# A change to a kernel

A Trainium2 kernel in Tile. Each change is traced through the code before it is run; then its result is given, and at the end why.

## The inputs

From the reference program:

~~~python
D_MODEL = 1024
BATCH = 1
SEQ = 256
DEPTH = 2
SGU_CHUNK = 128
SGU_GROUPS = 4
SGU_WIDTH = 512
SGU_GROUP_W = SGU_WIDTH // SGU_GROUPS
SSM_WIDTH = 512
SSM_GROUP = 16
SSM_GROUPS = SSM_WIDTH // SSM_GROUP
SSM_STATE = 64
DT_MIN = 0.001
DT_MAX = 0.1
ATT_HEADS = 8
HEAD_DIM = 64
ATT_WIDTH = ATT_HEADS * HEAD_DIM
MOBA_BLOCK = 256
MOBA_TOPK = 3
Q_CHUNK = 128
N_BRANCH = 3
IN_COLS = 2 * SGU_WIDTH + SSM_WIDTH + 3 * ATT_WIDTH + N_BRANCH * D_MODEL
D_FF = -(-8 * D_MODEL // (3 * 256)) * 256
DN_ALPHA = (2 * DEPTH) ** 0.25
DN_BETA = (8 * DEPTH) ** -0.25
LN_EPS = 1e-5
NEG_INF = -1e30
kernel_name = "gated_hybrid_gmlp_s5_moba_deepnorm"
~~~

The reference program's inputs, by name, type and shape:

~~~text
x: float32 [1, 256, 1024]
w_in: float32 [2, 1024, 6144]
sgu_ln_g: float32 [2, 512]
sgu_ln_b: float32 [2, 512]
sgu_w: float32 [2, 4, 128, 128]
sgu_b: float32 [2, 4, 128]
ssm_lambda_re: float32 [2, 32, 64]
ssm_lambda_im: float32 [2, 32, 64]
ssm_log_dt: float32 [2, 32]
ssm_b_re: float32 [2, 32, 64, 16]
ssm_b_im: float32 [2, 32, 64, 16]
ssm_c_re: float32 [2, 32, 16, 64]
ssm_c_im: float32 [2, 32, 16, 64]
ssm_d: float32 [2, 512]
glu_w: float32 [2, 512, 512]
glu_b: float32 [2, 512]
w_branch_a: float32 [2, 512, 1024]
w_branch_b: float32 [2, 512, 1024]
w_branch_c: float32 [2, 512, 1024]
w_out: float32 [2, 1024, 1024]
ln1_g: float32 [2, 1024]
ln1_b: float32 [2, 1024]
ffn_w1: float32 [2, 1024, 2816]
ffn_w3: float32 [2, 1024, 2816]
ffn_w2: float32 [2, 2816, 1024]
ln2_g: float32 [2, 1024]
ln2_b: float32 [2, 1024]
~~~

## The kernel

This version passes the check below. Parts that the changes do not touch are left out, as marked.

~~~python
import math
from contextlib import ExitStack
import concourse.bass as bass
import concourse.tile as tile
from concourse import mybir
from concourse._compat import with_exitstack
from concourse.masks import make_identity
F32 = mybir.dt.float32
F32R = mybir.dt.float32r
I32 = mybir.dt.int32
AF = mybir.ActivationFunctionType
OP = mybir.AluOpType
AX = mybir.AxisListType
P = 128
D = 1024
S = 256
DEPTH = 2
KD = D // P
FFT = 22
ALPHA = (2 * DEPTH) ** 0.25
EPS = 1e-5
GC = 0.044715
# ... lines 23 to 32 stand in the diff
    plan += [("in_as", 2560, q) for q in range(4)]
    plan += [("in_as", 1024, q) for q in range(4)]
    plan += [("in_as", 512, q) for q in range(4)]
    plan += [("in_ws", P * m, 0) for m in range(4)]
    plan += [("in_ws", 2048 + P * m, 0) for m in range(4)]
    plan += [("in_ws", 1536 + P * m, 0) for m in range(4)]
    for b in (0, 2):
        if b == 2:
# ... lines 41 to 50 left out
    done = 0
    for i in range(9):
        m = 4 + 2 * i
        plan += [("w1", m, 0), ("w1", m + 1, 0), ("w3", m, 0), ("w3", m + 1, 0)]
        plan += [("w2", kk, 0) for kk in range(done, done + W2_STEP[i])]
        done += W2_STEP[i]
    plan += [("w2", kk, 0) for kk in range(done, FFT)]
# ... lines 58 to 60 left out
class Weights:
    def __init__(self, nc, pool, wts):
        self.nc, self.pool, self.wts = nc, pool, wts
        self.n = DEPTH * NPC
        self.raw, self.split = {}, {}
        self.nr = self.ns = self.at = self.fin = 0
    def load(self, upto):
        while self.nr < min(upto, self.n):
            t = self.pool.tile([P, 1024], F32, tag="raw", name=f"raw{self.nr}", bufs=RAW)
# ... lines 70 to 73 left out
    def parts(self, i):
        return [slice(0, 512), slice(512, 1024)] if i == 0 else [slice(0, 1024)]
    def advance(self):
        nc = self.nc
        while self.ns < min(self.at + LOOK, self.fin + NSP, self.n):
# ... lines 79 to 83 left out
            for p in self.parts(i):
                nc.scalar.activation(hi[:, p], t[:, p], AF.Copy)
                nc.vector.tensor_tensor(lo[:, p], t[:, p], hi[:, p].bitcast(F32), OP.subtract)
            self.split[i] = (hi, lo)
            self.ns += 1
            self.load(i + 1 + RAW)
# ... lines 90 to 94 left out
    def finish(self):
        self.fin += 1
        self.advance()
class Flow:
    def __init__(self):
        self.pos, self.n, self.events = 0.0, 0, []
    def at(self, t, f):
        self.events.append((t, self.n, f))
        self.n += 1
    def after(self, d, f):
        self.at(self.pos + d, f)
    def tick(self, d=0.5):
        self.pos += d
        while True:
            due = [e for e in self.events if e[0] <= self.pos + 1e-9]
            if not due:
                return
            e = min(due, key=lambda e: e[:2])
            self.events.remove(e)
            e[2]()
@with_exitstack
def tile_hybrid_trunk(ctx: ExitStack, tc: tile.TileContext, x, xt, wts, prm, sbc, sgw, sgb, lng, sgl, out):
    nc = tc.nc
    V, A, G, T_ = nc.vector, nc.scalar, nc.gpsimd, nc.tensor
    cp = ctx.enter_context(tc.tile_pool(name="cp", bufs=1))
    wp = ctx.enter_context(tc.tile_pool(name="wp", bufs=1))
    sp = ctx.enter_context(tc.tile_pool(name="sp", bufs=1))
    psum = ctx.enter_context(tc.tile_pool(name="psum", bufs=1, space=bass.MemoryType.PSUM))
    ctx.enter_context(tc.manual_schedule())
    def work(tag, shape=(P, 512), name=None, bufs=2):
        return sp.tile(list(shape), F32, tag=tag, name=name or tag, bufs=bufs)
    banks = list(range(8))
    def bank(name):
        n = banks.pop(0)
        return psum.tile([P, 512], F32, tag=f"b{n}", name=name), lambda: banks.append(n)
    W = Weights(nc, wp, wts)
    fl = Flow()
    tick, after = fl.tick, fl.after
    prs = sp.tile([P, 56 * DEPTH], F32, tag="as", name="prs", bufs=3)
    xT = cp.tile([P, 2, KD, S], F32R, name="xT")
    xres = [None, None]
    ident = cp.tile([P, P], F32, name="ident")
    dist = cp.tile([P, 384], F32, name="dist")
    mhalf = cp.tile([P, 1], F32, name="mhalf")
    xtmp = [sp.tile([P, 1024], F32, tag=n, name=f"xt{t}") for t, n in enumerate(("kT", "qT"))]
    def load_xt(t, h):
        nc.sync.dma_start(xtmp[t][:, 512 * h:512 * h + 512], xt[t][:, 512 * h:512 * h + 512])
    load_xt(0, 0)
    W.load(1)
    load_xt(1, 0)
    nc.sync.dma_start(prs, prm)
    W.load(2)
    load_xt(0, 1)
    load_xt(1, 1)
    W.load(RAW)
    def split_x(src, t, k0, n=4):
        hi = xT[:, 0, k0:k0 + n, t * P:(t + 1) * P]
        A.activation(hi, src, AF.Copy)
        V.tensor_tensor(xT[:, 1, k0:k0 + n, t * P:(t + 1) * P], src, hi.bitcast(F32), OP.subtract)
    def x_first(t, h):
        split_x(xtmp[t].rearrange("p (k s) -> p k s", k=8)[:, 4 * h:4 * h + 4, :], t, 4 * h)
    wz = work("gq", (P, S), name="wz", bufs=3)
    V.memset(wz, 0.0)
    wb, wdone = bank("warm")
    for n in range(17):
        T_.matmul(wb[:, 0:S], wz[:, 0:P].bitcast(F32R), wz.bitcast(F32R), start=True, stop=True, skip_group_check=True)
    wdone()
    make_identity(nc, ident)
    G.iota(dist[:, 0:128], pattern=[[-1, 128]], base=0, channel_multiplier=1, allow_small_or_imprecise_dtypes=True)
    G.iota(dist[:, 128:384], pattern=[[-1, 256]], base=128, channel_multiplier=1, allow_small_or_imprecise_dtypes=True)
    G.affine_select(dist[:, 0:128], dist[:, 0:128], pattern=[[-1, 128]], compare_op=OP.is_ge, fill=BIG,
                    base=0, channel_multiplier=1)
    G.affine_select(dist[:, 128:384], dist[:, 128:384], pattern=[[-1, 256]], compare_op=OP.is_ge, fill=BIG,
                    base=128, channel_multiplier=1)
    G.memset(mhalf, -0.5)
    qsc = cp.tile([P, 4], F32, name="qsc")
    for h in range(8):
        G.memset(qsc[64 * (h % 2):64 * (h % 2) + 64, h // 2:h // 2 + 1], -0.125 * 2.0 ** (h + 1))
    NS = DEPTH * 16
    par = {n: cp.tile([P, NS], F32, name="par_" + n) for n in ("r", "c", "s", "cr", "ci", "r8", "c8", "s8")}
    d_half = cp.tile([P, 4 * DEPTH], F32, name="d_half")
    gb_half = cp.tile([P, 4 * DEPTH], F32, name="gb_half")
    ops = []
    def ssm_params():
        lre, lim, ldt = prs[:, 0:NS], prs[:, NS:2 * NS], prs[:, 2 * NS:3 * NS]
        scr = work("gq", name="scr", bufs=3)
# ... lines 181 to 190 left out
        ta, tb, td, te, dt, th, em, sn, cn, ua, ub = (free.pop() for _ in range(11))
# ... lines 192 to 263 left out
    def run_ops(n):
        for f in ops[:n]:
            f()
        del ops[:n]
    def mm(o, l, r, start, stop):
        T_.matmul(o, l, r, start=start, stop=stop, skip_group_check=True)
# ... lines 270 to 274 left out
    def act_mm(what, lhs, ktiles, evac, name, ev=1.0):
        npc = ktiles // 2
        outs, pcs = [None, None], []
        def go(q, t):
# ... lines 279 to 294 left out
    def act_stationary(what, lhs, ktiles, evac, name="pa", ev=1.0, mid=None):
        go = act_mm(what, lhs, ktiles, evac, name, ev)
# ... lines 297 to 301 left out
    def tile_by_tile(go, hooks={}):
# ... lines 303 to 318 left out
        b, done = bank(name)
# ... lines 320 to 328 left out
        A.activation(q, src, AF.Square, scale=math.sqrt(GC * (4 if half else 1)))
# ... lines 330 to 349 left out
    def ln_half(t, h, ps):
        c = slice(512 * h, 512 * h + 512)
        if h == 0:
            lns[t] = sp.tile([P, 2, 6], F32, tag="bst4", name="bst4", bufs=2)
        V.scalar_tensor_tensor(xres[t][:, c], xres[t][:, c], ALPHA, ps, OP.mult, OP.add)
        V.bn_stats(lns[t][:, h, :], xres[t][:, c])
    def ln_last(t, gb):
# ... lines 357 to 371 left out
        cs = [slice(512 * h, 512 * h + 512) for h in range(2)]
        for c in cs:
            V.scalar_tensor_tensor(y[:, c], y[:, c], mu, gb[0][:, c], OP.subtract, OP.mult)
        for n, c in enumerate(cs):
            V.scalar_tensor_tensor(y[:, c], y[:, c], rs, gb[1][:, c], OP.mult, OP.add)
            (nc.sync, nc.scalar)[n % 2].dma_start(outs[t][:, c], y[:, c])
    def ln_fin(t, gb, store=None):
        y = xres[t]
        mu, rs = rstd_of(lns.pop(t), EPS)
        for h in range(2):
            c = slice(512 * h, 512 * h + 512)
            V.scalar_tensor_tensor(y[:, c], y[:, c], mu, gb[0][:, c], OP.subtract, OP.mult)
            V.scalar_tensor_tensor(y[:, c], y[:, c], rs, gb[1][:, c], OP.mult, OP.add)
            if store is not None:
                nc.sync.dma_start(store[t][:, c], y[:, c])
    def tr4(src, name):
        b, done = bank(name)
        b = b.rearrange("p (k s) -> p k s", k=4)
        for k in range(4):
            T_.transpose(b[:, k, :], src[:, P * k:P * k + P], ident)
        return b, done
    def x_transpose(t, h):
        b, done = tr4(xres[t][:, 512 * h:512 * h + 512], "xtp")
        split_x(b, t, 4 * h)
        done()
    def split(hi, lo, src, scale=None):
        if scale is None:
            A.activation(hi, src, AF.Copy)
            V.tensor_tensor(lo, src, hi.bitcast(F32), OP.subtract)
        else:
            A.activation(hi, src, AF.Copy, scale=scale)
            V.scalar_tensor_tensor(lo, src, scale, hi.bitcast(F32), OP.mult, OP.subtract)
    def bcast(dst, src, n):
        nc.sync.dma_start(dst, bass.AP(tensor=src.tensor, offset=src.offset, ap=[[0, P], [1, n]]))
    def br_tiles(name):
        return [sp.tile([P, 4, S], F32R, tag="br" + s, name=name + s, bufs=2) for s in "hl"]
    def ssm_load(l):
        bst = work("tg", name="bst", bufs=TGB).rearrange("p (c i h) -> p c i h", c=2, i=16)
        nc.sync.dma_start(bst.rearrange("p c i h -> p (c i h)"), sbc[l, 0])
        cst = work("tg", name="cst", bufs=TGB).rearrange("p (c i h) -> p c i h", c=2, i=16)
        nc.sync.dma_start(cst.rearrange("p c i h -> p (c i h)"), sbc[l, 1])
        return bst, cst
    def doubling(E, view, tm, n, m_end):
        todo = []
        def step(m):
            k = min(m, m_end - m)
# ... lines 418 to 424 stand in the diff
            E.tensor_tensor(nw[:, 1], nw[:, 1], u[:, 0], OP.add)
        m = 1
        while m < m_end:
# ... lines 428 to 482 stand in the diff
            b = b.rearrange("p (i c m) -> p i c m", i=2, c=2)
            for k in range(2):
                for i in range(2):
                    T_.transpose(b[:, i, k], o[k][:, i].rearrange("p t c -> p (t c)"), ident)
# ... lines 487 to 497 stand in the diff
            for n in range(16):
# ... lines 499 to 509 stand in the diff
                done()
                for j in range(4):
                    V.scalar_tensor_tensor(kk[:, 0:16, j], diag, d_half[:, 4 * l + j:4 * l + j + 1], kk[:, 0:16, j],
                                           OP.mult, OP.add)
                kd = k_dram.rearrange("h (g r) -> g h r", g=8)
                for g in range(8):
                    nc.sync.dma_start(kd[g], kk[16 * g:16 * g + 16].rearrange("p m j -> p (m j)"))
            after(1.0, f)
# ... lines 518 to 537 stand in the diff
    k_dram = dram.tile([16, 32 * P], F32, name="kd")
    keep = [dram.tile([P, D], F32, name=f"keep{t}") for t in range(2)]
    outs = [out[t * P:(t + 1) * P] for t in range(2)]
    tab = cp.tile([P, 2, 16 * NCH], F32, name="tab")
    tabv = tab.rearrange("p c (i n) -> p c i n", i=16)
    dec = cp.tile([P, 16 * NCH], F32, name="dec")
# ... lines 544 to 550 stand in the diff
    diag = cp.tile([P, 16], F32, name="diag")
    G.memset(lam[:, 0, :, 0:1], 1.0)
    G.memset(lam[:, 1, :, 0:1], 0.0)
# ... lines 554 to 560 stand in the diff
    x_first(1, 0)
    run_ops(8)
    W.at += 1
    W.advance()
    x_first(0, 1)
    run_ops(8)
# ... lines 567 to 573 stand in the diff
        def at(t, f):
            fl.at(base + t, f)
        sg = {}
        def load_sg():
            for n, src in (("g", sgl[l, 0]), ("b", sgl[l, 1]), ("s", sgb[l])):
                sg[n] = work("tg", name="sg_" + n, bufs=TGB)
                bcast(sg[n], src, 512)
            sg["w"] = sp.tile([P, 4, P], F32, tag="wtr", name="wtr")
            nc.sync.dma_start(sg["w"], sgw[l])
            after(2.0, lambda: G.affine_select(sg["w"], sg["w"], pattern=[[0, 4], [1, P]], compare_op=OP.is_ge,
# ... lines 584 to 586 left out
        vt = [sp.tile([P, 512], F32, tag=f"vt{t}", name=f"vt{t}") for t in range(2)]
        def v_evac(t, b, done):
            A.activation(vt[t], b, AF.Copy)
# ... lines 590 to 592 left out
        else:
            tile_by_tile(act_mm("in_as", x_lhs, KD, v_evac, "pv", 0.5),
                         {(3, 0): lambda: x_transpose(1, 0), (4 % 4, 4 // 4): lambda: x_transpose(1, 1)})
        ut = [sp.tile([P, 512], F32, tag="brh", name=f"ut{t}", bufs=2) for t in range(2)]
        def u_evac(t, b, done):
            A.activation(ut[t], b, AF.Copy)
            done()
            after(0.5, lambda: nc.sync.dma_start(u_dram[P * t:P * t + P, :], ut[t]))
        act_stationary("in_as", x_lhs, KD, u_evac, name="pu", ev=0.5)
        def by_chunk(d):
            return d.rearrange("(n t) (g r) -> g n t r", t=LC, g=4)
        xch = []
        def u_load():
            xch.append(sp.tile([P, LC, P], F32, tag="brl", name="xch", bufs=2))
            for g in range(4):
                nc.sync.dma_start(xch[0][32 * g:32 * g + 32], by_chunk(u_dram)[g])
        def u_order():
            x = sp.tile([P, 8, LC, 16], F32, tag="brl", name="xgr", bufs=2)
            for h in range(2):
                A.activation(x[:, 4 * h:4 * h + 4], xch[0][:, :, 64 * h:64 * h + 64]
                             .rearrange("p t (g c) -> p g t c", c=16), AF.Copy)
            xch.append(x)
        def u_turn(h):
            b, done = bank("utp")
            for k in range(4):
                gg = 4 * h + k
                T_.transpose(b[:, P * k:P * k + P], xch[1][:, gg].rearrange("p t c -> p (t c)"), ident)
# ... lines 620 to 625 left out
        ss = {}
        def s_in(h):
            b, done = bank("psi")
            bv = b.rearrange("p (j c m) -> p j c m", j=2, c=2)
            for j2 in range(2):
                for q in range(2):
                    for g in range(4):
                        j = 2 * h + j2
                        qs = slice(64 * q, 64 * q + 64)
                        T_.matmul(bv[32 * g:32 * g + 32, j2, :, qs], uch[:, 4 * q + j, g, :], bch[:, 4 * j + g, :, qs],
                                  start=j2 == 0 and q == 0, stop=True, skip_group_check=True,
                                  tile_position=(0, 32 * g))
            def f():
                s_ = work("sv", (P, 2, 2, P), name="ssb")
                A.activation(s_, bv, AF.Copy)
                done()
                ss["s", h] = s_
            after(0.5, f)
        def s_turn(h):
            s_ = ss.pop(("s", h))
            b, done = bank("pst")
            for k in range(2):
                for j2 in range(2):
                    T_.transpose(b[:, 256 * k + P * j2:256 * k + P * j2 + P], s_[:, j2, k], ident)
            ss["t", h] = b.rearrange("p (c m) -> p c m", c=2), done
        def rotate(src, h):
            a = sp.tile([P, 2, 2, 256], F32, tag="zf", name="rot")
            V.tensor_tensor(a, src.unsqueeze(1).to_broadcast([P, 2, 2, 256]),
                            tab[:, :, 256 * h:256 * h + 256].unsqueeze(2).to_broadcast([P, 2, 2, 256]), OP.mult)
            return a
        def s_demod(h):
            b, done = ss.pop(("t", h))
            a = rotate(b, h)
            done()
            v = ss["v", h] = work("sv", (P, 2, 256), name="vch")
            V.tensor_tensor(v[:, 0], a[:, 0, 0], a[:, 1, 1], OP.add)
            V.tensor_tensor(v[:, 1], a[:, 0, 1], a[:, 1, 0], OP.subtract)
        def s_scan(h, c):
            v = ss["v", h]
            if c == 0:
                ss["w", h] = work("sg", (P, 2, 256), name="wch", bufs=1)
            V.tensor_tensor_scan(ss["w", h][:, c], dec[:, 256 * h:256 * h + 256], v[:, c], 0.0, OP.mult, OP.add)
        def s_mod(h):
            if h == 0:
                for c in range(2):
                    ss["S", c] = sp.tile([P, 16, NCH + 1], F32, tag="ss", name="sst", bufs=2)
                    G.memset(ss["S", c][:, :, 0:1], 0.0)
            a = rotate(ss["w", h], h)
            o = [ss["S", c][:, 8 * h:8 * h + 8, 1:] for c in range(2)]
            av = a.rearrange("p k c (i n) -> p k c i n", i=8)
            V.tensor_tensor(o[0], av[:, 0, 0], av[:, 1, 1], OP.subtract)
            V.tensor_tensor(o[1], av[:, 0, 1], av[:, 1, 0], OP.add)
        def y_own():
            for q in range(2):
                b, done = bank(f"pyc{q}")
                ss["y", q] = b.rearrange("p (t j c) -> p t j c", t=LC, j=4), b, done
                for j in range(4):
                    for g in range(4):
                        T_.matmul(ss["y", q][0][32 * g:32 * g + 32, :, j], uch[:, 4 * q + j, g, :],
                                  tchv[:, 2 * g + q, :, j], start=j == 0, stop=False, skip_group_check=True,
                                  tile_position=(0, 32 * g))
        def y_past(h):
            for j in (2 * h, 2 * h + 1):
                for c in range(2):
                    for g in range(4):
# ... lines 691 to 697 stand in the diff
            for q in range(2):
                _, b, done = ss.pop(("y", q))
                gelu2(zs[:, :, 64 * q:64 * q + 64], b.rearrange("p (t m) -> p t m", t=LC), half=True, done=done)
        def z_store():
            for g in range(4):
                nc.sync.dma_start(by_chunk(z_dram)[g], ss["z"][32 * g:32 * g + 32])
        zt = []
        zf = []
        def z_load():
            for t in range(2):
                ss["zk", t] = work("sv", (P, 512), name="ztk")
                nc.sync.dma_start(ss["zk", t], z_dram[P * t:P * t + P, :])
        def z_turn(t):
            if not zt:
                zt.extend(br_tiles("z"))
                zf.append(sp.tile([P, 4, S], F32, tag="zf", name="zf"))
            b, done = tr4(ss.pop(("zk", t)), "ztp")
            tcs = slice(t * P, t * P + P)
            def f():
                split(zt[0][:, :, tcs], zt[1][:, :, tcs], b)
                A.activation(zf[0][:, :, tcs], b, AF.Copy)
                done()
            after(0.5, f)
        t0 = SSM_AT[l]
        for h in range(2):
            at(t0 + 0.5 * h, lambda h=h: s_in(h))
            at(t0 + 1.5 + 0.5 * h, lambda h=h: s_turn(h))
            at(t0 + 2.5 + 1.5 * h, lambda h=h: s_demod(h))
            for c in range(2):
                at(t0 + 3.0 + 1.5 * h + 0.5 * c, lambda h=h, c=c: s_scan(h, c))
            at(t0 + 4.0 + 1.5 * h, lambda h=h: s_mod(h))
        at(t0 + 6.0, y_own)
        at(t0 + 6.5, lambda: y_past(0))
        at(t0 + 7.0, lambda: y_past(1))
        at(t0 + 7.5, y_gelu)
        at(t0 + 9.5, z_store)
        tz = max(t0 + 11.5, 35.5)
# ... lines 735 to 737 left out
        vv = sp.tile([P, 2, 512], F32, tag="mrg", name="vv", bufs=2)
        def sg_ln(t):
            y = vv[:, t, :]
            st = sp.tile([P, 2, 6], F32, tag="bst", name="bst", bufs=2)
            V.bn_stats(st[:, 0, :], y)
            mu, rs = rstd_of(st[:, 0:1, :], 4 * EPS)
            nm = sp.tile([P, 1], F32, tag="nm", name="nm", bufs=2)
            G.tensor_scalar(nm, mu, rs, -1.0, OP.mult, OP.mult)
# ... lines 746 to 752 stand in the diff
        for m2 in range(2):
            b, done = ws_pair("in_ws", "psu")
            after(0.5, lambda b=b, m2=m2, done=done: gelu2(uu[:, 2 * m2:2 * m2 + 2, :], b, done=done))
        bra = br_tiles("bra")
        def sgu_mix(t, d):
            b, done = bank("pmx")
            b = b.rearrange("p (g t) -> p g t", g=4)
            for g in range(4):
                T_.matmul(b[:, g, :], vv[:, t, P * g:P * g + P], sg["w"][:, g, :], start=True, stop=True,
                          skip_group_check=True)
            def f():
                tm = work("gq", (P, 4, P), name="sgm", bufs=3)
                V.tensor_tensor(tm, b, sg["s"].rearrange("p (g t) -> p g t", g=4), OP.add)
                done()
                tcs = slice(t * P, t * P + P)
                V.scalar_tensor_tensor(tm, uu[:, :, tcs], 0.5, tm, OP.mult, OP.mult)
                after(1.0, lambda: split(bra[0][:, :, tcs], bra[1][:, :, tcs], tm))
            after(d, f)
        at(20.75, lambda: sgu_mix(0, 1.0))
        at(21.25, lambda: sgu_mix(1, 0.5))
        kT = sp.tile([P, 4, S], F32, tag="kT", name="kT")
        qT = None
        for n, sc in enumerate((1.0, 0.125)):
            if n == 1:
                qT = sp.tile([P, 4, S], F32, tag="qT", name="qT")
            for m2 in range(2):
                b, done = ws_pair("in_ws", "pkq")
                dst = (kT, qT)[n][:, 2 * m2:2 * m2 + 2, :]
                sc = 1.0 if n == 0 else qsc[:, 2 * m2:2 * m2 + 2]
                def f(b=b, dst=dst, sc=sc, n=n, done=done):
                    for m in range(2):
                        A.activation(dst[:, m], b[:, m], AF.Copy, scale=1.0 if n == 0 else sc[:, m:m + 1])
                    done()
                after(0.5, f)
        brc = []
        at_s, at_o = {}, {}
        def att_s(h):
            m, o = divmod(h, 2)
            rr = slice(64 * o, 64 * o + 64)
            b, done = bank("pss")
            T_.matmul(b[:, 0:128], qT[rr, m, 0:P], kT[rr, m, 0:P], start=True, stop=True, skip_group_check=True)
            T_.matmul(b[:, 128:384], qT[rr, m, P:S], kT[rr, m, :], start=True, stop=True, skip_group_check=True)
            at_s[h] = b, done
        def att_max(h):
            sc = work("as", (P, 384), bufs=3)
            st = sp.tile([P, 3, 2], F32, tag="ast", name="ast", bufs=3 + 1)
            seg = [sc[:, 0:128], sc[:, 128:384]]
            b, done = at_s[h]
            for i, (c0, c1) in enumerate(((0, 128), (128, 384))):
                V.tensor_tensor_reduce(seg[i], b[:, c0:c1], dist[:, c0:c1], 2.0 ** -(h + 1), 3e38, OP.add, OP.min,
                                       st[:, 0, i:i + 1])
            done()
            for i in range(2):
                A.activation(seg[i], seg[i], AF.Exp, bias=st[:, 0, i:i + 1], scale=-1.0, accum_out=st[:, 1, i:i + 1])
            at_s[h] = sc, st, seg
        def att_norm(h):
            sc, st, seg = at_s[h]
            V.reciprocal(st[:, 2], st[:, 1])
            for i in range(2):
                A.activation(seg[i], seg[i], AF.Copy, scale=st[:, 2, i:i + 1])
        def att_t(h):
            sc = at_s.pop(h)[0]
# ... lines 815 to 821 stand in the diff
        def att_v(h):
            m, o = divmod(h, 2)
            pt = at_s.pop(h)
            if o == 0:
                at_o[m] = pvy[:, 0:S]
            po = at_o[m][64 * o:64 * o + 64]
            hc = slice(64 * h, 64 * h + 64)
            tp = (0, 64 * o)
            T_.matmul(po[:, 0:256], vt[0][:, hc], pt[:, 0:256], start=True, stop=False, skip_group_check=True,
                      tile_position=tp)
            T_.matmul(po[:, 128:256], vt[1][:, hc], pt[:, 256:384], start=False, stop=True, skip_group_check=True,
                      tile_position=tp)
            if o == 1:
                if not brc:
                    brc.extend(br_tiles("brc"))
                after(0.5, lambda: split(brc[0][:, m, :], brc[1][:, m, :], at_o[m][:, 0:S]))
        for h in range(8):
            t0 = ATT_AT + ATT_STEP * h
            at(t0, lambda h=h: att_s(h))
            at(t0 + 1.0, lambda h=h: att_max(h))
            at(t0 + 2.25, lambda h=h: att_norm(h))
            at(t0 + 4.0, lambda h=h: att_t(h))
            at(t0 + 5.25, lambda h=h: att_v(h))
        def load_x():
            for t in range(2):
                xres[t] = sp.tile([P, D], F32, tag=("kT", "qT")[t], name=f"xres{t}")
                nc.sync.dma_start(xres[t], x[t] if l == 0 else keep[t])
        at(ATT_AT + ATT_STEP * 7 + 8, load_x)
        merged = []
        def gates(c, mid=None):
            tg = [None, None]
            def evac(t, b, done):
                tg[t] = work("tg", name=f"tg{t}", bufs=TGB)
                A.activation(tg[t], b, AF.Tanh, scale=0.5)
                done()
            act_stationary("in_as", x_lhs, KD, evac, "pg", 2.0, mid)
            return tg
        def merge(t, c, tg, ps, done, first):
            cc = slice(512 * c, 512 * c + 512)
            if first:
                V.scalar_tensor_tensor(merged[t][:, cc], tg, 1.0, ps, OP.add, OP.mult)
                done()
# ... lines 864 to 870 stand in the diff
            if n == 1:
                tgb = [gates(0)]
            for c in range(2):
                tg = gates(c)
                if n == c == 0:
                    merged = [sp.tile([P, D], F32, tag="mrg", name=f"mg{t}", bufs=2) for t in range(2)]
                act_stationary("br" + b, br_lhs(br), 4,
                               lambda t, ps, done, c=c, tg=tg, n=n: merge(t, c, tg[t], ps, done, n == 0), "pb", 1.5)
        brb = br_tiles("brb")
        def glu_evac(b, m2):
            t = work("gq", (P, 2, S), name="gl", bufs=3)
            for m in range(2):
                mi = 2 * m2 + m
                A.activation(t[:, m], b[:, m], AF.Tanh, scale=0.5, bias=gb_half[:, 4 * l + mi:4 * l + mi + 1])
            mc = slice(2 * m2, 2 * m2 + 2)
            V.scalar_tensor_tensor(t, t, 1.0, zf[0][:, mc, :], OP.add, OP.mult)
            split(brb[0][:, mc, :], brb[1][:, mc, :], t, 0.5)
        def glu():
            for m2 in range(2):
                h_, l_ = W.get("glu")
                b, done = bank("pglu")
                b = b.rearrange("p (m s) -> p m s", m=2)
                for m in range(2):
                    for k in range(4):
                        c0 = (4 * m + k) * P
                        mm3(b[:, m, :], h_[:, c0:c0 + P], l_[:, c0:c0 + P], zt[0][:, k, :], zt[1][:, k, :],
                            k == 0, k == 3, False)
                    if m == 1:
                        W.finish()
                        after(0.5, lambda b=b, m2=m2, done=done: (glu_evac(b, m2), done()))
                    tick()
        tgb.append(gates(1, glu))
        def m_transpose(t, h):
            b, done = tr4(merged[t][:, 512 * h:512 * h + 512], "mtp")
            ks, tcs = slice(4 * h, 4 * h + 4), slice(t * P, t * P + P)
# ... lines 906 to 909 left out
        def branch_b(t, c):
            o, done = bank(f"pbb{t}{c}")
            for q in range(2):
                if t == 0:
                    pcs.append(W.get("brb"))
# ... lines 915 to 932 left out
        def load_gb(gb, n):
            for i in range(2):
                gb.append(sp.tile([P, D], F32, tag="mrg", name=f"ln{n}{i}", bufs=2))
# ... lines 936 to 940 left out
        def out_evac(c):
            def evac(t, b, done):
                ln_half(t, c, b)
# ... lines 944 to 948 left out
        tile_by_tile(act_mm("out", x_lhs, KD, out_evac(1), "po", (0.0, 1.0)),
                     {(3, 1): lambda: x_transpose(0, 0)})
        x_transpose(0, 1)
        gb2 = []
        def swi(o, p1, done1, p3, done3, then):
            t = work("sg", name="swt", bufs=1)
            if len(p1.shape) == 3:
                t = t.rearrange("p (a b) -> p a b", a=p1.shape[1])
            A.activation(t, p1, AF.Tanh, scale=0.5)
            def f():
                V.scalar_tensor_tensor(t, t, 1.0, p1, OP.add, OP.mult)
                done1()
                V.tensor_tensor(o, t, p3, OP.mult)
                done3()
                after(0.5, then)
            after(0.5, f)
# ... lines 965 to 968 left out
        p1 = {}
        def h_first(t, *p3):
            hh = work("sv", name="hh", bufs=2)
            def tr():
                b, done = tr4(hh, "htp")
                tcs = slice(t * P, t * P + P)
                after(0.5, lambda: (split(h0[0][:, :, tcs], h0[1][:, :, tcs], b, 0.5), done()))
# ... lines 976 to 991 stand in the diff
                a2[t, c] = bank(f"f{t}{c}")
            tiles, i = hT[kk]
            cs = slice(512 * c, 512 * c + 512)
            mm3(a2[t, c][0], pc[0][:, cs], pc[1][:, cs], tiles[0][:, i, t * P:(t + 1) * P],
                tiles[1][:, i, t * P:(t + 1) * P], kk == 0, kk == FFT - 1, True)
        done = 0
        for i in range(9):
# ... lines 999 to 1001 left out
            hh = work("sv", (P, 2, S), name="hh2", bufs=2)
            s = slice(2 * (i % 2), 2 * (i % 2) + 2)
            after(0.5, lambda hh=hh, pp=pp, hc=hc, s=s: swi(
# ... lines 1005 to 1007 left out
            for _ in range(W2_STEP[i]):
                pc = W.get("w2")
                for t in range(2):
                    for c in range(2):
                        w2_part(done, t, c, pc)
                    if t == 1:
                        W.finish()
                    tick()
                done += 1
# ... lines 1017 to 1029 stand in the diff
                x_transpose(0, h)
        tick(1.0)
        fl.pos = base + NPC
    assert not fl.events
_ARGS = ["x", "xt", "wts", "prm", "sbc", "sgw", "sgb", "lng", "sgl"]
def layout(inp):
    import numpy as np
    a = {k: np.asarray(v) for k, v in inp.items()}
# ... lines 1038 to 1042 left out
    wts = np.empty((DEPTH * NPC, P, 1024), f)
# ... lines 1044 to 1048 left out
    for l in range(DEPTH):
# ... lines 1050 to 1069 left out
    def pairs(z):
        z = z.reshape((DEPTH, 4, 2, 4, 64) + z.shape[3:])
        z = z.transpose((2, 4, 0, 3, 1) + tuple(range(5, z.ndim)))
        return z.reshape((P, DEPTH, 16) + z.shape[5:])
    def states(z):
        return pairs(z).reshape(P, DEPTH * 16)
    def chans(z):
        return z.reshape(DEPTH, 4, P).transpose(2, 0, 1).reshape(P, DEPTH * 4)
    dd = a["ssm_d"].reshape(DEPTH, 4, 2, 4, 16).transpose(1, 2, 4, 0, 3).reshape(P, DEPTH * 4)
# ... lines 1079 to 1083 left out
    r["sbc"] = np.ascontiguousarray(np.stack([b, c], 1).transpose(2, 1, 0, 3, 4, 5).reshape(DEPTH, 2, P, 512))
    r["sgw"] = np.ascontiguousarray(a["sgu_w"].transpose(0, 3, 1, 2))
    r["sgb"] = np.ascontiguousarray(a["sgu_b"].reshape(DEPTH, 512))
    r["lng"] = np.ascontiguousarray(np.stack(
        [np.stack([a["ln1_g"], a["ln1_b"]], 1), np.stack([a["ln2_g"], a["ln2_b"]], 1)], 1))
    r["sgl"] = np.ascontiguousarray(np.stack([a["sgu_ln_g"], a["sgu_ln_b"]], 1))
    return r
def kernel(**inputs):
    import concourse.bacc as _bacc
    import concourse.tile as _tile
    from concourse import mybir as _mybir
    from concourse.bass_utils import run_bass_kernel_spmd as _run
    nc = _bacc.Bacc("TRN2", target_bir_lowering=False, num_devices=1, dynamic_dma_scratch_size=1024)
    data = layout(inputs)
    arrays, args = {}, []
    for name in _ARGS:
        v = data[name]
        arrays[f"in_{name}_dram"] = v
        args.append(nc.dram_tensor(f"in_{name}_dram", v.shape, _mybir.dt.from_np(v.dtype), kind="ExternalInput").ap())
    args.append(nc.dram_tensor("out_0_dram", (S, D), _mybir.dt.float32, kind="ExternalOutput").ap())
    with _tile.TileContext(nc) as tc:
        tile_hybrid_trunk(tc, *args)
    r = _run(nc, [arrays], core_ids=[0])
    return r.results[0]["out_0_dram"].reshape(1, S, D)
~~~

## The check

Each version is built for the chip and then run in the instruction-level simulator with its race detector on. The run must end, and the outputs must be finite and agree with the reference within bounds. A version can fail by a data race, a semaphore race, a deadlock, NaN or inf, wrong values, a read of memory that it has not written, or a refusal by the build. The simulator fills memory that was never written with NaN and refuses most reads of bytes that still belong to an earlier tile. Tile gives a tile its slot at its first write; tiles of one tag take their slots in the order in which the code first writes them, while other ready work may be reordered; a deadlock over slots is found when the kernel is built. The race detector takes semaphore waits and drains, with what follows from them, as order. Queue order serves between TensorE's matmuls and transposes, except in the row-tile case below; on another engine it does not order a compute instruction's write after an earlier compute instruction's read, whatever the distance. It also counts as data races, when nothing orders them, two engines on one PSUM bank and 32-partition quadrant, reads included; two matmuls from different row tiles of one tiling mode into one bank and quadrant; and two Pool instructions in which different Q7 cores both read or both write the same 16 partitions, the cores being counted from each operand's start partition. A wait on an engine's compute instruction covers its earlier compute instructions. Most reads of SBUF or PSUM bytes last written under another tensor's name are refused, padding included.

## Change 1, to the kernel above

~~~diff
--- before.py
+++ after.py
@@ -23,10 +23,10 @@
 GS = math.sqrt(2.0 / math.pi)
 BIG = 2.56e32
 LC, NCH = 8, 32
-SSM_AT = (32.0, 16.5)
-W2_STEP = (3, 2, 2, 2, 2, 2, 2, 2, 1)
-RAW, NSP, LOOK = 4, 6, 4
-TGB = 5
+SSM_AT = (38.0, 17.0)
+W2_STEP = (3, 2, 2, 2, 2, 2, 2, 1, 2)
+RAW, NSP, LOOK = 3, 7, 4
+TGB = 4
 ATT_AT, ATT_STEP = 24.5, 1.85
 def piece_plan():
     plan = []
@@ -418,7 +418,8 @@
             cm = view[:, 0:1, :, m - 1:m].to_broadcast([P, 2, n, k])
             sm = view[:, 1:2, :, m - 1:m].to_broadcast([P, 2, n, k])
             nw = view[:, :, :, m:m + k]
-            u = tm[:, :n * 2 * k].rearrange("p (c i t) -> p c i t", i=n, c=2)
+            t = work("gq", (P, 512), name="tmt", bufs=3) if tm is None else tm
+            u = t[:, :n * 2 * k].rearrange("p (c i t) -> p c i t", i=n, c=2)
             E.tensor_tensor(u, view[:, :, :, 0:k], sm, OP.mult)
             E.tensor_tensor(nw, view[:, :, :, 0:k], cm, OP.mult)
             E.tensor_tensor(nw[:, 0], nw[:, 0], u[:, 1], OP.subtract)
@@ -428,55 +429,59 @@
             todo.append(lambda m=m: step(m))
             m *= 2
         return todo
-    def ssm_prep(l, at, E, t0, d, lag, c0, dc, lt):
+    def ssm_prep(l, at, t0, tb, c0, dc, b0, db, lag, lt):
         lc = slice(16 * l, 16 * l + 16)
         bst, cst = ssm_load(l)
         st = {}
         def scale_c():
             for c, f in enumerate((0.5, -0.5)):
-                A.activation(cst[:, c], cst[:, c], AF.Copy, scale=f)
-        def bbar():
-            bu = st["bu"] = work("tg", (P, 2, 16, 16), name="bu", bufs=TGB)
-            bq = work("gq", (P, 2, 16, 16), name="bq", bufs=3)
+                A.activation(cch[c][:, :, 0:16], cst[:, c], AF.Copy, scale=f)
+        def bbar(c):
+            if c == 0:
+                st["bu"] = work("tg", (P, 2, 16, 16), name="bu", bufs=TGB)
+                st["bq"] = work("gq", (P, 2, 16, 16), name="bq", bufs=3)
+            bu, bq = st["bu"], st["bq"]
             bc = {n: par[n][:, lc].unsqueeze(2).to_broadcast([P, 16, 16]) for n in ("cr", "ci")}
-            for c in range(2):
-                G.tensor_tensor(bq[:, 0], bst[:, 0], bc["cr" if c == 0 else "ci"], OP.mult)
-                G.tensor_tensor(bq[:, 1], bst[:, 1], bc["ci" if c == 0 else "cr"], OP.mult)
-                G.tensor_tensor(bu[:, c], bq[:, 0], bq[:, 1], OP.subtract if c == 0 else OP.add)
-            bb = st["bb"] = sp.tile([P, 2, 16, 32], F32, tag="zf", name="bb")
-            G.memset(bb, 0.0)
-            for q in range(2):
-                pr = slice(64 * q, 64 * q + 64)
-                A.activation(bb[pr, :, :, 16 * q:16 * q + 16], bu[pr], AF.Copy)
+            V.tensor_tensor(bq[:, 0], bst[:, 0], bc["cr" if c == 0 else "ci"], OP.mult)
+            V.tensor_tensor(bq[:, 1], bst[:, 1], bc["ci" if c == 0 else "cr"], OP.mult)
+            V.tensor_tensor(bu[:, c], bq[:, 0], bq[:, 1], OP.subtract if c == 0 else OP.add)
+            if c == 1:
+                bb = st["bb"] = sp.tile([P, 2, 16, 32], F32, tag="zf", name="bb")
+                G.memset(bb, 0.0)
+                for q in range(2):
+                    pr = slice(64 * q, 64 * q + 64)
+                    A.activation(bb[pr, :, :, 16 * q:16 * q + 16], bu[pr], AF.Copy)
         def tables():
-            tm = work("gq", (P, 512), name="tm", bufs=3)
+            tm = work("as", (P, 288), name="tml", bufs=3)
             todo = []
             for c, n in enumerate(("c", "s")):
                 todo.append(lambda c=c, n=n: V.tensor_tensor(lam[:, c, :, 1:2], par[n][:, lc].unsqueeze(2),
                                                              par["r"][:, lc].unsqueeze(2), OP.mult))
             todo += doubling(V, lam[:, :, :, 1:9], tm, 16, 8)
+            return todo
+        def frame():
+            todo = []
             for c, n in enumerate(("c8", "s8")):
                 todo.append(lambda c=c, n=n: V.tensor_copy(tabv[:, c, :, 0:1], par[n][:, lc].unsqueeze(2)))
-            todo += doubling(V, tabv, tm, 16, NCH)
+            todo += doubling(V, tabv, None, 16, NCH)
             todo.append(lambda: V.tensor_copy(decv[:, :, 1:], par["r8"][:, lc].unsqueeze(2)
                                               .to_broadcast([P, 16, NCH - 1])))
             return todo
-        def cmul(eng, o_re, o_im, x_re, x_im, y_re, y_im, tm, conj):
-            return [lambda: (eng.tensor_tensor(o_re, x_re, y_re, OP.mult), eng.tensor_tensor(tm, x_im, y_im, OP.mult)),
-                    lambda: (eng.tensor_tensor(o_re, o_re, tm, OP.add if conj else OP.subtract),
-                             eng.tensor_tensor(o_im, x_im, y_re, OP.mult)),
-                    lambda: (eng.tensor_tensor(tm, x_re, y_im, OP.mult),
-                             eng.tensor_tensor(o_im, o_im, tm, OP.subtract if conj else OP.add))]
+        def cmul(o_re, o_im, x_re, x_im, y_re, y_im, tm, conj):
+            return [lambda: (V.tensor_tensor(o_re, x_re, y_re, OP.mult), V.tensor_tensor(tm, x_im, y_im, OP.mult)),
+                    lambda: (V.tensor_tensor(o_re, o_re, tm, OP.add if conj else OP.subtract),
+                             V.tensor_tensor(o_im, x_im, y_re, OP.mult)),
+                    lambda: (V.tensor_tensor(tm, x_re, y_im, OP.mult),
+                             V.tensor_tensor(o_im, o_im, tm, OP.subtract if conj else OP.add))]
         def b_chunk(c):
             ii = slice(2 * c, 2 * c + 2)
             bt = sp.tile([P, 2, 2, LC, 16], F32, tag="ss", name="bct", bufs=2)
-            o = [bt[:, k] for k in range(2)]
-            tm = work("gq", (P, 2, LC, 16), name="tm", bufs=3)
+            o = st["bct", c] = [bt[:, k] for k in range(2)]
+            tm = work("sv", (P, 2, LC, 16), name="tmb")
             x = [st["bu"][:, k, ii].unsqueeze(2).to_broadcast([P, 2, LC, 16]) for k in range(2)]
             y = [lam[:, k, ii, LC - 1::-1].unsqueeze(3).to_broadcast([P, 2, LC, 16]) for k in range(2)]
-            for f in cmul(G, o[0], o[1], x[0], x[1], y[0], y[1], tm, False):
-                f()
-            st["bct", c] = o
+            for n, f in enumerate(cmul(o[0], o[1], x[0], x[1], y[0], y[1], tm, False)):
+                after(db / 3 * n, f)
         def b_transpose(c):
             o = st.pop(("bct", c))
             b, done = bank("btp")
@@ -487,11 +492,11 @@
             after(0.5, lambda: (A.activation(bch[:, 2 * c:2 * c + 2], b, AF.Copy), done()))
         def c_chunk(c):
             ii = slice(4 * c, 4 * c + 4)
-            tm = work("gq", (P, 4, LC, 16), name="tm", bufs=3)
-            x = [cst[:, k, ii].unsqueeze(2).to_broadcast([P, 4, LC, 16]) for k in range(2)]
+            tm = work("gq", (P, 4, LC, 16), name="tmc", bufs=3)
+            x = [cch[k][:, ii, 0:16].unsqueeze(2).to_broadcast([P, 4, LC, 16]) for k in range(2)]
             y = [lam[:, k, ii, 1:LC + 1].unsqueeze(3).to_broadcast([P, 4, LC, 16]) for k in range(2)]
-            o = [cch[k][:, ii].rearrange("p i (t c) -> p i t c", c=16) for k in range(2)]
-            for n, f in enumerate(cmul(E, o[0], o[1], x[0], x[1], y[0], y[1], tm, True)):
+            o = [cch[k][:, ii, 16:].rearrange("p i (t c) -> p i t c", c=16) for k in range(2)]
+            for n, f in enumerate(cmul(o[0], o[1], x[0], x[1], y[0], y[1], tm, True)):
                 after(dc / 3 * n, f)
         def response():
             b, done = bank("kch")
@@ -499,11 +504,8 @@
                 j, g = divmod(n, 4)
                 o = b[32 * g:32 * g + 32, P * j:P * j + P]
                 for k in range(2):
-                    for part in range(2):
-                        r = cch[k][:, n, 0:112] if part else cst[:, k, n, :]
-                        oo = o[:, 16:128] if part else o[:, 0:16]
-                        T_.matmul(oo, st["bb"][:, k, n, :], r, start=j == 0 and k == 0 and part == 0,
-                                  stop=k == 1, skip_group_check=True, tile_position=(0, 32 * g))
+                    T_.matmul(o, st["bb"][:, k, n, :], cch[k][:, n, 0:P], start=j == 0 and k == 0, stop=k == 1,
+                              skip_group_check=True, tile_position=(0, 32 * g))
             def f():
                 kk = work("gq", (P, P, 4), name="kk", bufs=3)
                 A.activation(kk, b.rearrange("p (j m) -> p m j", j=4), AF.Copy)
@@ -518,20 +520,22 @@
         def response_load(t):
             nc.sync.dma_start(tch[16 * t:16 * t + 16, :, 64 * t:4 * P],
                               k_dram.rearrange("h (g m) -> h g m", g=8)[:, :, 0:4 * P - 64 * t])
-        at(t0, scale_c)
-        at(t0, bbar)
-        tb = tables()
-        for n, f in enumerate(tb):
-            at(t0 + 0.125 * n if n < 14 else t0 + 3.0 + 0.5 * n, f)
+        at(t0 - 1.5, scale_c)
+        for n, f in enumerate(tables()):
+            at(t0 + 0.25 * n, f)
+        for n, f in enumerate(frame()):
+            at(tb + 1.25 * n, f)
+        for c in range(4):
+            at(c0 + dc * c, lambda c=c: c_chunk(c))
+        for c in range(2):
+            at(c0 + dc * c + 0.5 * dc, lambda c=c: bbar(c))
         for c in range(8):
-            at(t0 + 2.0 + d * c, lambda c=c: b_chunk(c))
-            at(t0 + 2.0 + d * c + lag, lambda c=c: b_transpose(c))
-        for c in range(4):
-            at(t0 + c0 + dc * c, lambda c=c: c_chunk(c))
-        t1 = t0 + c0 + 4 * dc + 1.0
+            at(b0 + db * c, lambda c=c: b_chunk(c))
+            at(b0 + db * c + lag, lambda c=c: b_transpose(c))
+        t1 = c0 + 4 * dc + 1.5
         at(t1, response)
         for t in range(LC):
-            at(t1 + 3.0 + lt * t, lambda t=t: response_load(t))
+            at(t1 + 3.5 + lt * t, lambda t=t: response_load(t))
     dram = ctx.enter_context(tc.tile_pool(name="dram", bufs=1, space=bass.MemoryType.DRAM))
     u_dram = dram.tile([S, 512], F32, name="ud")
     z_dram = dram.tile([S, 512], F32, name="zd")
@@ -544,7 +548,7 @@
     decv = dec.rearrange("p (i n) -> p i n", i=16)
     lam = cp.tile([P, 2, 16, LC + 1], F32, name="lam")
     bch = cp.tile([P, 16, 2, P], F32, name="bch")
-    cch = [cp.tile([P, 16, P], F32, name="cch" + s) for s in "ri"]
+    cch = [cp.tile([P, 16, P + 16], F32, name="cch" + s) for s in "ri"]
     tch = cp.tile([P, 8, 4 * P], F32, name="tch")
     tchv = tch.rearrange("p g (m j) -> p g m j", j=4)
     uch = cp.tile([P, 8, 4, NCH], F32, name="uch")
@@ -554,7 +558,7 @@
     G.memset(decv[:, :, 0:1], 0.0)
     G.memset(tch, 0.0)
     V.tensor_reduce(diag, ident.rearrange("p (b c) -> p c b", c=16), AX.X, OP.add)
-    ssm_prep(0, lambda t, f: fl.at(t, f), V, 8.0, 2.25, 4.25, 6.0, 3.0, 0.75)
+    ssm_prep(0, lambda t, f: fl.at(t, f), 10.5, 24.0, 12.5, 2.25, 22.0, 1.6, 3.0, 0.75)
     x_first(0, 0)
     W.at = 1 - LOOK
     W.advance()
@@ -567,7 +571,7 @@
     x_first(1, 1)
     W.at = 0
     for i in range(20):
-        fl.at(0.5 * i, lambda: run_ops(6))
+        fl.at(0.5 * i, lambda: run_ops(5))
     for l in range(DEPTH):
         base = float(l * NPC)
         fl.pos = base
@@ -691,7 +695,7 @@
                         for q in range(2):
                             qs = slice(64 * q, 64 * q + 64)
                             T_.matmul(ss["y", q][0][32 * g:32 * g + 32, :, j],
-                                      ss["S", c][qs, 4 * j + g, 0:NCH], cch[c][qs, 4 * j + g, :], start=False,
+                                      ss["S", c][qs, 4 * j + g, 0:NCH], cch[c][qs, 4 * j + g, 16:], start=False,
                                       stop=c == 1, skip_group_check=True, tile_position=(64 * q, 32 * g))
         def y_gelu():
             zs = ss["z"] = sp.tile([P, LC, P], F32, tag="zf", name="zs")
@@ -746,7 +750,7 @@
             def f():
                 A.activation(y, y, AF.Identity, bias=nm, scale=rs)
                 after(0.5, lambda: V.tensor_tensor(y, y, sg["g"], OP.mult))
-                after(1.0, lambda: G.tensor_tensor(y, y, sg["b"], OP.add))
+                after(1.0, lambda: V.tensor_tensor(y, y, sg["b"], OP.add))
             after(2.0, f)
         act_stationary("in_as", x_lhs, KD, lambda t, b, done: gelu2(vv[:, t, :], b, then=lambda: sg_ln(t), done=done), ev=1.0)
         uu = sp.tile([P, 4, S], F32, tag="mrg", name="uu", bufs=2)
@@ -815,7 +819,7 @@
             b, done = bank("ppt")
             for i in range(3):
                 T_.transpose(b[:, P * i:P * i + P], sc[:, P * i:P * i + P], ident)
-            pt = work("at", (P, 384), bufs=3)
+            pt = work("at", (P, 384), bufs=2)
             A.activation(pt, b[:, 0:384], AF.Copy)
             done()
             at_s[h] = pt
@@ -864,7 +868,7 @@
             else:
                 V.scalar_tensor_tensor(tg, tg, 1.0, ps, OP.add, OP.mult)
                 done()
-                G.tensor_tensor(merged[t][:, cc], merged[t][:, cc], tg, OP.add)
+                V.tensor_tensor(merged[t][:, cc], merged[t][:, cc], tg, OP.add)
         def br_lhs(br):
             return lambda part, k, t: br[part][:, k, t * P:(t + 1) * P]
         for n, (b, br) in enumerate((("a", bra), ("c", brc))):
@@ -976,16 +980,16 @@
             swi(hh, *p1[t], *p3, lambda: after(1.0, tr))
         go1 = act_mm("w1as", x_lhs, KD, lambda t, *b: p1.__setitem__(t, b), "p1", 0.0)
         go3 = act_mm("w3as", x_lhs, KD, h_first, "p3", 1.5)
-        for n, (go, q, t) in enumerate([(go1, q, 0) for q in range(4)] + [(go3, q, 0) for q in range(2)] +
-                                       [(go1, q, 1) for q in range(4)] + [(go3, q, 0) for q in range(2, 4)] +
+        for n, (go, q, t) in enumerate([(go1, q, 0) for q in range(4)] + [(go3, 0, 0)] +
+                                       [(go1, q, 1) for q in range(4)] + [(go3, q, 0) for q in range(1, 4)] +
                                        [(go3, q, 1) for q in range(4)]):
-            if n in (5, 6):
-                x_transpose(1, int(n == 6))
+            if n in (4, 5):
+                x_transpose(1, n - 4)
             go(q, t)
         after(1.0, lambda: load_gb(gb2, 1))
         if l + 1 < DEPTH:
             pos0 = fl.pos
-            after(6.0, lambda: ssm_prep(l + 1, lambda t, f: fl.at(pos0 + t, f), G, 8.0, 2.75, 5.25, 24.0, 2.5, 1.0))
+            after(2.0, lambda: ssm_prep(l + 1, lambda t, f: fl.at(pos0 + t, f), 6.0, 8.0, 8.0, 3.0, 22.0, 3.0, 4.5, 1.5))
         a2 = {}
         def w2_part(kk, t, c, pc):
             if kk == 0:
@@ -1017,13 +1021,16 @@
         last = [W.get("w2") for _ in range(done, FFT)]
         end = l == DEPTH - 1
         for t in range(2):
-            for c in range(2):
-                for n, kk in enumerate(range(done, FFT)):
-                    w2_part(kk, t, c, last[n])
-                    if t == c == 1:
-                        W.finish()
-                    tick(0.25)
-                after(0.25, lambda t=t, c=c: (ln_half(t, c, a2[t, c][0]), a2[t, c][1]()))
+            order = [(c, n) for c in range(2) for n in range(FFT - done)]
+            if t == 1 and not end:
+                order = [(c, n) for n in range(FFT - done) for c in range(2)]
+            for c, n in order:
+                w2_part(done + n, t, c, last[n])
+                if t == c == 1:
+                    W.finish()
+                tick(0.25)
+                if n == FFT - done - 1:
+                    after(0.25, lambda t=t, c=c: (ln_half(t, c, a2[t, c][0]), a2[t, c][1]()))
             after(0.25, lambda t=t: ln_last(t, gb2) if end else ln_fin(t, gb2, keep))
         if l < DEPTH - 1:
             for h in range(2):
~~~

### Trace

1. The diff, hunk by hunk.
- Constants: `SSM_AT`, `W2_STEP`, `RAW` 4→3, `NSP` 6→7, `TGB` 5→4 (tag `tg`).
- `doubling`: scratch is passed in, or drawn per step from `gq`.
- `ssm_prep`: new times; `bbar` is split in two and its arithmetic goes to VectorE; scaled C goes into `cch` columns 0:16; `tml` uses `as`, `tmb` uses `sv`; `b_chunk` is spread over time.
- `c_chunk`/`response`: `cch` is `[P,16,144]`; one matmul replaces two.
- Call times and `run_ops(5)`.
- `y_past` reads `16:`.
- Two Pool adds move to VectorE.
- `pt` goes to 2 slots of `at`.
- FFN start order and `x_transpose` at n = 4, 5.
- Layer 1 prep call.
- Final w2 order.

2. `W2_STEP`. The old sum is 3+7·2+1 = 18; the new is 3+6·2+1+2 = 18. `last` still holds FFT−18 = 4 pieces. At i=7 one piece, kk=15, is taken; at i=8, kk=16 and 17, whose hidden pair 16, 17 belongs to i=6. Nothing is read earlier than before.

3. Weight slots. `advance` splits while ns is below `min(at + LOOK, fin + NSP, n)`. Before change 1 the FFN start took four go1 pieces and two go3 pieces in the t=0 pass, six held; now four and one, five held, against NSP 7. `last` holds four. With RAW=3, `self.load(i + 1 + RAW)` comes after the split of piece i, so the new raw load needs only a slot whose readers are already issued.

4. `cch` layout. `scale_c` writes `cch[c][:, :, 0:16]` at t0−1.5 = 9.0. `c_chunk` reads those columns at 12.5 and writes `16:`, 128 columns viewed as `(t c)` with t=8, c=16. `response` reads `0:P`: 16 scaled C columns plus the first 112 products, exactly the two old parts. `y_past` reads `16:`, 128 columns into `[32, 8, 16]`. Every byte is written, under its own name.

5. Response flags. `start=j == 0 and k == 0` clears once per quadrant g, at n=g. The clear covers the bank in that quadrant; later j use other columns and overwrite where bits are clear, and k=1 accumulates. This is the rule in the Trainium skill's PSUM page. The four g write separate quadrants with `tile_position=(0, 32 * g)`, one row tile, so no row-tile conflict.

6. Layer 0 order. `tables` has 2+3 steps (m=1,2,4), at 10.5 to 11.5. `c_chunk` runs at 12.5, 14.75, 17, 19.25, the last third at 20.75. `bbar` runs at 13.625 and 15.875; `response` at 12.5+9+1.5 = 23. `frame` has 2+5+1 steps, 24.0 to 32.75, ahead of `s_demod` at 40.5. `response_load` ends at 26.5+5.25 = 31.75, ahead of `y_own` at 44.

7. Scratch sizes. For `lam`, k is at most 4: 16·2·4 = 128 of 288. For `tabv`, k is at most 16: 512 of 512. `tmb` is 256 columns in a 512-column tag. No tag grows through these.

8. Is `bct` deadlocked in the two `ss` slots? Chunk c is written at 22+1.6c and transposed at +3.0; chunk c+2 starts at +3.2, after that transpose is issued. In layer 1, 4.5 is below 6. The last transpose, 22+11.2+3 = 36.2, precedes `s_in` at 38, and `sst` is written at 42. Each product third ends by +1.07 (+2.0 in layer 1). That closes it.

9. `sv`: `tmb` lives 1.07 in layer 0, where `ssb` comes at 38.5. In layer 1 it lives 2.0 beside `hh2`, which is written and read within about one unit and recurs only after several pieces. Two slots suffice. `pt` lives 1.25 at step 1.85, so two slots of `at` suffice.

10. `tg` with four slots. `cst` is now dead after 9.0, where it used to live until `response`; that is one tile fewer. `bu` lives from 13.625 to about 34.3. Gates hold two tiles, or two plus the kept `tgb`, four in all. But `bst`, `bu` and the three `sg` tiles are five tiles if `load_sg` is issued between 9.0 and 13.625: then the `bu` write on VectorE would wait for a `bst` reader or an `sg` reader behind it on the same queue. The line that calls `load_sg` (584 to 586) is left out. `sg["g"]` is read only after gelu, `sg_ln` and its `after(2.0, f)` and 0.5, that is around 17, so a later load is possible. This stays open.

11. `run_ops`: 16 + 20·5 = 116 operations by 9.5. Before, `bbar` and the first table steps at 8.0 were registered ahead of the 8.0 batch, so they followed 16+16·6 = 112. The parameters those steps read are complete at 112; the new first read is at 10.5. Lines 192 to 263 with the total are left out.

12. FFN start. `x_transpose(1, 0)` moves one place earlier, to n=4. It needs `ln_fin` for t=1 issued; the evacuation delay is 1.0 and four `go` calls pass first. The delay of `ln_fin` is in left-out lines. `x_transpose(1, 1)` at n=5 comes before the first go1 call with t=1, so every reader follows its write.

13. Layer 1 prep. The call at pos0+2 precedes its first event at pos0+4.5. `bch` is rewritten from about 26.5 after pos0, long after layer 0's `s_in`. The b chunks end near 45 of the roughly 58 remaining pieces.

14. Final w2 order. With t=1 and not the end, n is outer and c inner; `W.finish` still follows c=1 for n=0..3, after both t have used the piece. `ln_half` for c=0 is queued before c=1, and `ln_fin` after both. This holds.

15. VectorE `bbar` and the moved adds take fp32 SBUF operands from partition 0: legal. Tile supplies their waits.

16. The space effect of `NSP` +1, `RAW` −1, `TGB` −1, `at` −1 and `cch` +2 KiB cannot be totalled, as the split tiles are left out.

17. No printed line gives a certain fault. The riskiest new access is the `cch` read in `response`, closed by `scale_c` at 9.0 and `c_chunk` ending at 20.75. The remaining doubt is a `tg` slot deadlock through `load_sg`. The forecast is a pass.

Verdict before the run: it passes the check (chance of passing: 64 in 100).

### Result

The version deadlocked.

~~~text
DeadlockException: Deadlock detected!
Tile raw21_669 (needed by I-670, InstDMACopy from kernel.py::71) is waiting for a slot of tag 'raw' of pool 'wp' (bufs=3); all of that tag's slots are held by raw18_526, raw19_564, raw20_607.
Tile bu_646 (needed by I-650, InstTensorTensor from kernel.py::447) is waiting for a slot of tag 'tg' of pool 'sp' (bufs=4); all of that tag's slots are held by bst_162, sg_b_550, sg_g_548, sg_s_552.
If the tiles on a line above must be live at the same time, raise bufs= for their tag or give some of them another tag.
  line 1111, in kernel: with _tile.TileContext(nc) as tc:
~~~

## Trying a fix

Step 10 named it: `sg_g_548`, `sg_b_550`, `sg_s_552` and `bst_162` fill `tg` before `bu_646`, whose VectorE write stands ahead of their readers; `raw21_669` likely just queues behind. Both `bbar` halves must precede `load_sg`, yet follow the 9.5 parameters; 9.75 and 10.25 keep four slots.

~~~diff
--- before.py
+++ after.py
@@ -529,5 +529,5 @@
             at(c0 + dc * c, lambda c=c: c_chunk(c))
         for c in range(2):
-            at(c0 + dc * c + 0.5 * dc, lambda c=c: bbar(c))
+            at(t0 - 0.75 + 0.5 * c, lambda c=c: bbar(c))
         for c in range(8):
             at(b0 + db * c, lambda c=c: b_chunk(c))
~~~

With `bu` written first and `bst` and `cst` then dead, `bu` and three `sg` tiles make four. The tile numbers put `load_sg` likely past 11. Layer 1 moves `bbar` to 5.25 and 5.75 after pos0, past its load at 2. `bq` lives shorter and no space is added. The doubts are the hidden load time, a pile-up in `gq` and a later fault that this deadlock masked. A pass is somewhat more likely than not. Chance of passing: 71 in 100.

The patched version passed the check.

The run confirms that this move of `bbar` cures the fault for the check; the patched version was not run on a chip. It tests neither half alone, nor whether layer 1 needed the move; the failed build reported no deadlock there. "Both `bbar` halves must precede `load_sg`" is too strong: the first `bu` write has to get a slot before all three `sg` tiles fill theirs. The load time and "the 9.5 parameters" rest partly on left-out lines. Given up are the later `bbar` times and a shorter hold on `bu`; a later `load_sg` is another place, which was not tried.

## Why change 1 failed

A tile's first write needs a free slot, and a slot is freed only by its holder's last use. A deadlock follows when those uses must wait for the blocked write, by standing behind it on a queue whose order is fixed (here by `tc.manual_schedule()`) or through a chain of waits. Before the change `bbar` ran whole at 8.0, so `bst` was finished early, and five slots seated `bu`, `cst` and the three `sg` tiles even while `cst` still waited for `response`.

On a chip. The build stops while the instructions are being ordered, so no program exists and nothing reaches a chip.

The trace in hindsight. Step 10 named the right five tiles and even the blocked `bu` write, then left it open: "a later load is possible". It reckoned only with `sg["g"]`, read around 17. The printed `sgu_mix(0, 1.0)` at 20.75 reads `sg["s"]`, so that tile's last use comes well after `bbar(0)` at 13.625. What stayed unproved was the load time, whose call is left out. Step 17 then forecast a pass over that open doubt.

Step 10 also said `cst` "is one tile fewer". That is true after `scale_c`, but `bst` now lived until `bbar(1)` at 15.875 instead of 8.0, which cancels the saving while `TGB` fell by one. The patched version ends `bst` at 10.25 and so keeps the saving.

Step 3 holds for `raw` taken alone; the message shows `raw` stuck together with `tg`, a coupling that the step did not consider.

To carry over. When a change lowers a tag's `bufs`, or moves a tile's first write or last read, list every other tile of that tag alive at each first write, with its last reader. If those tiles fill the slots and every one's last reader must wait for the write, by standing behind it on a queue whose order is fixed, as under `tc.manual_schedule()`, or through a chain of waits, expect a deadlock.
